# A change to a kernel

A Trainium2 kernel in Tile. Each change is traced through the code before it is run; then its result is given, and at the end why.

## The inputs

From the reference program:

~~~python
D_MODEL = 1024
BATCH = 1
SEQ = 512
DEPTH = 1
MEM_LEN = 256
CONV_CH = 512
CONV_GROUPS = 8
CONV_WIDTH = 3
MOBA_HEADS = 8
MOBA_HEAD_DIM = 64
MOBA_WIDTH = MOBA_HEADS * MOBA_HEAD_DIM
MOBA_BLOCK = 256
MOBA_TOPK = 3
MOBA_QCHUNK = 16
MEM_HEADS = 4
MEM_HEAD_DIM = 128
MEM_WIDTH = MEM_HEADS * MEM_HEAD_DIM
N_BRANCH = 3
IN_SPLITS = [CONV_CH, CONV_CH, CONV_CH, MOBA_WIDTH, MOBA_WIDTH, MOBA_WIDTH, MEM_WIDTH,
             D_MODEL, D_MODEL, D_MODEL]
IN_COLS = sum(IN_SPLITS)
D_FF = 2816
FFN_CONV_WIDTH = 3
EPS = 1e-6
kernel_name = "hybrid_gated_conv_moba_memxattn_block"
_drawn_inputs = setup_inputs
def setup_inputs(seed: int = 0) -> dict:
    key = jax.random.key(seed)
    ks = jax.random.split(key, 24)
    nrm = lambda k, shape, scale: jax.random.normal(k, shape, jnp.float32) * scale
    D = D_MODEL
    return {
        "x": nrm(ks[0], (BATCH, SEQ, D), 1.0),
        "mem": nrm(ks[1], (BATCH, MEM_LEN, D), 1.0),
        "g_mix": 1.0 + nrm(ks[2], (D,), 0.02),
        "w_in": nrm(ks[3], (D, IN_COLS), D ** -0.5),
        "b_gate": nrm(ks[4], (N_BRANCH * D,), 0.02),
        "conv_w": nrm(ks[5], (CONV_WIDTH, CONV_CH), CONV_WIDTH ** -0.5),
        "conv_b": nrm(ks[6], (CONV_CH,), 0.02),
        "moba_q_gain": 1.0 + nrm(ks[7], (MOBA_HEAD_DIM,), 0.02),
        "moba_k_gain": 1.0 + nrm(ks[8], (MOBA_HEAD_DIM,), 0.02),
        "g_mem": 1.0 + nrm(ks[9], (D,), 0.02),
        "w_mem_kv": nrm(ks[10], (D, 2 * MEM_WIDTH), D ** -0.5),
        "memq_gain": 1.0 + nrm(ks[11], (MEM_HEAD_DIM,), 0.02),
        "memk_gain": 1.0 + nrm(ks[12], (MEM_HEAD_DIM,), 0.02),
        "w_br_conv": nrm(ks[13], (CONV_CH, D), CONV_CH ** -0.5),
        "w_br_moba": nrm(ks[14], (MOBA_WIDTH, D), MOBA_WIDTH ** -0.5),
        "w_br_mem": nrm(ks[15], (MEM_WIDTH, D), MEM_WIDTH ** -0.5),
        "w_o": nrm(ks[16], (D, D), D ** -0.5),
        "g_ffn": 1.0 + nrm(ks[17], (D,), 0.02),
        "w_up": nrm(ks[18], (D, 2 * D_FF), D ** -0.5),
        "ffn_conv_w": nrm(ks[19], (FFN_CONV_WIDTH, D_FF), FFN_CONV_WIDTH ** -0.5),
        "ffn_conv_b": nrm(ks[20], (D_FF,), 0.02),
        "w_down": nrm(ks[21], (D_FF, D), D_FF ** -0.5),
    }
def setup_inputs(seed=0):
    import zlib
    import numpy as np
    out = dict(_drawn_inputs(seed))
    spreads = {}
    factors = {'g_mix': 2.931,
     'b_gate': 8.0,
     'conv_b': 21.052,
     'moba_q_gain': 25.127,
     'moba_k_gain': 30.624,
     'g_mem': 8.0,
     'memq_gain': 8.0,
     'memk_gain': 8.0,
     'g_ffn': 14.063,
     'ffn_conv_b': 19.57}
    for name, (base, spread) in spreads.items():
        noise = np.random.default_rng([zlib.crc32(name.encode()), seed]).standard_normal(out[name].shape)
        drawn = base * np.exp(spread * noise) if base else spread * noise
        out[name] = __import__('jax').numpy.asarray(drawn.astype(out[name].dtype))
    for name, factor in factors.items():
        out[name] = (out[name] * factor).astype(out[name].dtype)
    return out
~~~

## The kernel

This version passes the check below.

~~~python
from contextlib import ExitStack
import concourse.bass as bass
import concourse.bass_isa as bass_isa
import concourse.tile as tile
from concourse import mybir
from concourse._compat import with_exitstack
F32 = mybir.dt.float32
FR = mybir.dt.float32r
AF = mybir.ActivationFunctionType
ALU = mybir.AluOpType
RED = bass_isa.ReduceOp
AX = mybir.AxisListType
P = 128
S = 512
D = 1024
KD = D // P
ML = 256
NF = 22
EPS = 1e-6
NEG = -3.0e38
LOOK = 2
AHEAD = 5
NWARM = 16
FAST = frozenset(range(6, 21))
LEAD = 7
SPILL = (14, 15, 16, 17)
PLAN = """
x0 c0 c1 x1 c2 x2 q0 q1 x0 c0 c1 Q0 x1 c2 Q1 c3 x3 x4 q2 c4 x2 q1 c3 Q2 q3 x5 x6 c5 q4 x7 x3 Q3
x4 q2 c4 Q4 q3 x5 Q5 q5 q6 q7 x6 c5 Q6 q4 x7 q5 q6 q7 m0 m1 m2 m3 c6 m4 m5 m6 m7 R0 R0 m0 R0 R0
m1 R0 c7 m2 m3 c6 R0 R0 R0 R0 R0 m4 m5 m6 m7 c7 n0 n1 n2 n3 Q7 Q7 c8 c8 n4 n5 n6 n7 s0 s1 K0 K1
c9 c9 s2 s3 N0 c10 h0 N0 c10 N0 h0 N0 h0 N0 K2 c11 h1 c11 N0 h1 h1 K3 c12 h2 c12 N0 h2 N0 h2 N0
K0 K1 V0 V1 c13 h3 c13 h3 h3 V2 V3 K2 K3 c14 h4 c14 h4 h4 V4 V5 c15 h5 c15 h5 h5 V6 V7 N0 c16 h6
c16 h6 h6 C0 h7 h7 h7
"""
VEC = {}
_c = 0
for _n, _w in (
    ("g_mix", 8), ("g_mem", 8), ("g_ffn", 8), ("b_gate", 24),
    ("conv_w", 12), ("conv_b", 4),
    ("q_gain", 1), ("k_gain", 1), ("mq_gain", 1), ("mk_gain", 1),
    ("f_w", 66), ("f_b", 22),
):
    VEC[_n] = (_c, _w)
    _c += _w
NVEC = _c
T_B, T_C, T_X, T_Q, T_K, T_V, T_QM, T_G = 0, 4, 8, 12, 16, 20, 24, 28
def weight_units():
    u = []
    def inner(m, c, nk):
        u.extend((m, k, c) for k in range(nk))
    def outer(m, cs, nk):
        u.extend((m, k, c) for k in range(nk) for c in cs)
    outer("w_in", range(T_QM, T_QM + 4), KD)
    for c in range(4):
        inner("w_mem_kv", c, KD)
    outer("w_mem_kv", range(4, 8), KD)
    for c in range(4):
        for t in (T_C, T_X, T_B):
            inner("w_in", t + c, KD)
    for p in range(4):
        if p == 3:
            outer("w_in", range(T_V, T_V + 4), KD)
        inner("w_in", T_Q + p, KD)
        inner("w_in", T_K + p, KD)
    for g, m, ahead in ((0, "w_br_conv", 0), (2, "w_br_mem", 0), (1, "w_br_moba", AHEAD)):
        n = max(ahead, 1)
        for j in range(n):
            inner("w_in", T_G + 8 * g + j, KD)
        for j in range(8):
            inner(m, j, 4)
            if n + j < 8:
                inner("w_in", T_G + 8 * g + n + j, KD)
    outer("w_o", range(4), KD)
    for c in range(4, 8):
        inner("w_o", c, KD)
    outer("w_up", (0, NF, 1, NF + 1), KD)
    for f in range(2, NF):
        if f in FAST:
            for ks in (range(4), range(4, KD)):
                for c in (f, NF + f):
                    u.extend(("w_up", k, c) for k in ks)
        else:
            inner("w_up", f, KD)
            inner("w_up", NF + f, KD)
    outer("w_down", range(4), NF)
    for c in range(4, 8):
        inner("w_down", c, NF)
    return u
def piece_sizes(n):
    s = [2, 2, 4]
    while sum(s) < n:
        s.append(min(8, n - sum(s)))
    return s
@with_exitstack
def layer_kernel(ctx: ExitStack, tc: tile.TileContext, xT, memT, vecs, ws, outT):
    nc = tc.nc
    units = weight_units()
    sizes = piece_sizes(len(units))
    cp = ctx.enter_context(tc.tile_pool(name="cp", bufs=1))
    wp = ctx.enter_context(tc.tile_pool(name="wp", bufs=3))
    tp = ctx.enter_context(tc.tile_pool(name="tp", bufs=8))
    ps = ctx.enter_context(tc.tile_pool(name="ps", bufs=1, space=bass.MemoryType.PSUM))
    hp = ctx.enter_context(tc.tile_pool(name="hp", bufs=16))
    mp = ctx.enter_context(tc.tile_pool(name="mp", bufs=8))
    ctx.enter_context(tc.manual_schedule(engines={mybir.EngineType.PE}))
    mid = ctx.enter_context(ExitStack())
    cm = mid.enter_context(tc.tile_pool(name="cm", bufs=1))
    count = [0]
    def nm(s):
        count[0] += 1
        return f"{s}_{count[0]}"
    tmps = [0]
    def tmp(n=S, dt=F32):
        i = tmps[0]
        if i is not None:
            tmps[0] = (i + 1) % 10
            if i >= 8:
                return cm.tile([P, n], dt, tag="tmp", name=nm("tmp"), bufs=2)
        return tp.tile([P, n], dt, tag="tmp", name=nm("tmp"), bufs=8)
    PSB = {"acc": 4, "s": 2, "m": 2}
    def bank(tag="acc"):
        return ps.tile([P, 512], F32, tag=tag, name=nm(tag), bufs=PSB[tag])
    warm = cm.tile([P, ML], FR, name="warm")
    nc.vector.memset(warm.bitcast(F32), 0.0)
    vec = cp.tile([P, NVEC], F32, name="vec")
    nc.scalar.dma_start(vec, vecs)
    def V(name, i=0):
        c = VEC[name][0] + i
        return vec[:, c : c + 1]
    nc.scalar.preload_act_table_set("natural_log_exp_and_others")
    eps = cp.tile([P, 1], F32, name="eps")
    nc.vector.memset(eps, EPS)
    half_b = cp.tile([P, 24], F32, name="half_b")
    tasks = []
    clock = [0]
    def spawn(gen, delay=0):
        tasks.append([clock[0] + delay, gen])
    def advance():
        clock[0] += 1
        for t in list(tasks):
            if t[0] <= clock[0]:
                try:
                    t[0] = clock[0] + next(t[1])
                except StopIteration:
                    tasks.remove(t)
    st = {"u": 0, "left": 0, "off": 0, "loaded": 0, "dram": 0, "cut": 0, "use": 0, "n": 0, "look": 0}
    raws, cuts = {}, {}
    def load_piece():
        i = st["loaded"]
        if i >= len(sizes):
            return
        n = sizes[i]
        raw = wp.tile([P, 8 * P], F32, tag="raw", name=nm("raw"), bufs=3)
        d0 = st["dram"]
        nc.sync.dma_start(
            raw[:, : n * P], ws[d0 : d0 + n * P * P].rearrange("(p c) -> p c", p=P)
        )
        st["dram"] = d0 + n * P * P
        raws[i] = raw
        st["loaded"] = i + 1
    def cut_steps():
        i = st["cut"]
        if i >= len(sizes):
            return
        while st["loaded"] <= i:
            load_piece()
        m = sizes[i] * P
        raw = raws.pop(i)
        hi = wp.tile([P, 8 * P], FR, tag="hi", name=nm("hi"), bufs=3)
        lo = wp.tile([P, 8 * P], FR, tag="lo", name=nm("lo"), bufs=3)
        nc.scalar.activation(hi[:, :m], raw[:, :m], AF.Copy)
        st["cut"] = i + 1
        yield
        nc.vector.tensor_sub(lo[:, :m], raw[:, :m], hi[:, :m].bitcast(F32))
        cuts[i] = (hi, lo)
    def cut_piece():
        for _ in cut_steps():
            pass
    def take(want, n=1):
        for i in range(n):
            assert units[st["u"] + i] == want[i], (units[st["u"] + i], want[i])
        if st["left"] == 0:
            i = st["use"]
            st["use"] = i + 1
            while st["cut"] <= min(i + st["look"], len(sizes) - 1):
                cut_piece()
            while st["loaded"] < min(st["cut"] + 2, len(sizes)):
                load_piece()
            cuts.pop(i - 1, None)
            st["left"], st["off"] = sizes[i], 0
        assert st["left"] >= n
        hi, lo = cuts[st["use"] - 1]
        o = st["off"] * P
        st["off"] += n
        st["left"] -= n
        st["u"] += n
        return hi[:, o : o + n * P], lo[:, o : o + n * P]
    def passed(n):
        st["n"] += n
        while st["n"] >= 4:
            st["n"] -= 4
            advance()
    def mm3(out, l, r, start, stop):
        nc.tensor.matmul(out, l[0], r[0], start=start, stop=False)
        nc.tensor.matmul(out, l[1], r[0], start=False, stop=False)
        nc.tensor.matmul(out, l[0], r[1], start=False, stop=stop)
    def split_steps(dst, src, scale=None):
        hi, lo = dst
        if scale is None:
            nc.scalar.activation(hi, src, AF.Copy)
            yield
            nc.vector.tensor_sub(lo, src, hi.bitcast(F32))
        else:
            nc.scalar.activation(hi, src, AF.Copy, scale=scale)
            yield
            nc.vector.scalar_tensor_tensor(
                lo, src, scale, hi.bitcast(F32), op0=ALU.mult, op1=ALU.subtract
            )
    def split(dst, src, scale=None):
        for _ in split_steps(dst, src, scale):
            pass
    def proj_inner(mat, col, rhs, tag="acc"):
        out = bank(tag)
        nk = len(rhs)
        for k in range(nk):
            mm3(out, take([(mat, k, col)]), rhs[k], k == 0, k == nk - 1)
            if k < nk - 1:
                passed(1)
        return out
    def proj_outer(mat, cols, rhs, tags):
        outs = [bank(t) for t in tags]
        nk = len(rhs)
        for k in range(nk):
            for o, c in zip(outs, cols):
                mm3(o, take([(mat, k, c)]), rhs[k], k == 0, k == nk - 1)
            if k < nk - 1:
                passed(len(cols))
        return outs
    def small(n):
        return tp.tile([P, n], F32, tag=f"ty{n}", name=nm("ty"), bufs=6)
    def fold(dst, src, op):
        nc.vector.tensor_reduce(
            dst, src.rearrange("p (b i) -> p b i", i=32), axis=AX.X, op=op, apply_transpose=True
        )
    def spread(dst, src):
        n = src.shape[-1]
        nc.vector.transpose(
            dst.rearrange("p (b i) -> p b i", i=32),
            src.unsqueeze(2).to_broadcast([src.shape[0], n, 32]),
        )
    def join_steps(part, op, width=P, act=True):
        def shift(n):
            swap = small(part.shape[-1])
            for a in range(0, P, n):
                dst, src = swap[a : a + n, :], part[a ^ n : (a ^ n) + n, :]
                if act:
                    nc.scalar.activation(dst, src, AF.Copy)
                else:
                    nc.vector.tensor_copy(dst, src)
            return swap
        if width == P:
            swap = shift(64)
            yield
            nc.vector.tensor_tensor(part, part, swap, op=op)
            yield
        swap = shift(32)
        yield
        nc.vector.tensor_tensor(part, part, swap, op=op)
    def join(part, op, width=P):
        for _ in join_steps(part, op, width):
            pass
    def root_steps(w, v):
        s = small(v.shape[-1])
        nc.scalar.activation(s, v, AF.Ln, bias=eps)
        nc.scalar.activation(s, s, AF.Exp, scale=-0.5)
        yield
        nc.vector.scalar_tensor_tensor(w, v, EPS, s, op0=ALU.add, op1=ALU.mult)
        yield
        nc.vector.scalar_tensor_tensor(w, w, -0.5, s, op0=ALU.mult, op1=ALU.mult)
        yield
        nc.vector.scalar_tensor_tensor(w, w, 1.5, s, op0=ALU.add, op1=ALU.mult)
    def inv_root(v):
        w = small(v.shape[-1])
        for _ in root_steps(w, v):
            pass
        return w
    def row_steps(out, w, mean):
        part = small(mean.shape[-1] // 32)
        fold(part, mean, ALU.add)
        yield
        yield from join_steps(part, ALU.add, act=False)
        yield
        yield from root_steps(w, part)
        yield
        spread(out, w)
    def head_norm(q, gain, wait):
        n = q.shape[-1]
        sq = tmp()[:, :n]
        nc.scalar.activation(sq, q, AF.Square, scale=P ** -0.5)
        part = small(n // 32)
        fold(part, sq, ALU.add)
        join(part, ALU.add)
        r = inv_root(part)
        yield wait
        rows = tmp()[:, :n]
        spread(rows, r)
        nc.vector.scalar_tensor_tensor(q, q, gain, rows, op0=ALU.mult, op1=ALU.mult)
    yp = mid.enter_context(tc.tile_pool(name="yp", bufs=8))
    att = mid.enter_context(ExitStack())
    vp = att.enter_context(tc.tile_pool(name="vp", bufs=8))
    sp = att.enter_context(tc.tile_pool(name="sp", bufs=2))
    start = ExitStack()
    start.enter_context(
        tc.manual_schedule(
            engines={
                mybir.EngineType.DVE, mybir.EngineType.Activation, mybir.EngineType.SP
            }
        )
    )
    xr, mraw, xs = [], [], []
    def load_x(k):
        xr.append(mp.tile([P, S], F32, tag="mj", name=nm("xr")))
        nc.sync.dma_start(xr[k], xT[:, k, :])
    def load_mem(k):
        mr = vp.tile([P, 2, ML], F32, tag="v", name=nm("mr"))
        nc.sync.dma_start(mr, memT[:, k : k + 2, :])
        mraw.extend([mr[:, 0, :], mr[:, 1, :]])
    for step in "xwwxwxxwxxwxxmwmmm":
        if step == "x":
            load_x(len(xr))
        elif step == "w":
            load_piece()
        else:
            load_mem(len(mraw))
    ss_x = vp.tile([P, S], F32, tag="v", name="ss_x")
    rb = cm.tile([P, S], F32, name="rb")
    spots = [("st", 9)] * 8 + [("ph", 4)] * 3 + [("pl", 4)] * 3 + [("S", 2)] * 2
    spots = iter(spots)
    def spot():
        tag, n = next(spots)
        return sp.tile([P, 1280 if tag == "S" else S], FR, tag=tag, name=nm("xs"), bufs=n)[:, :S]
    junk = bank("s")
    for _ in range(NWARM):
        nc.tensor.matmul(junk[:, :ML], warm[:, :P], warm, start=True, stop=True)
    ss_m = sp.tile([P, ML], F32, tag="mb", name="ss_m", bufs=2)
    rmb = sp.tile([P, ML], F32, tag="mb", name="rmb", bufs=2)
    rmw = cp.tile([P, 8], F32, name="rmw")
    rmcol = cp.tile([P, 2], F32, name="rmcol")
    qacc = [bank("acc") for _ in range(4)]
    mh, hx, qm_n, kk, km, vm = ([] for _ in range(6))
    def x_split(k):
        xs.append((spot(), spot()))
        yield from split_steps(xs[k], xr[k], V("g_mix", k))
    def m_split(k):
        t = yp.tile([P, 2 * ML], FR, tag="yb", name=nm("mh"), bufs=8)
        mh.append((t[:, :ML], t[:, ML:]))
        yield from split_steps(mh[k], mraw[k], V("g_mem", k))
    def x_square(k):
        t = tmp() if k else ss_x
        nc.scalar.activation(t, xr[k], AF.Square, scale=D ** -0.5)
        yield
        if k:
            nc.vector.tensor_add(ss_x, ss_x, t)
    def m_square(k):
        t = tmp()[:, :ML] if k else ss_m
        nc.scalar.activation(t, mraw[k], AF.Square, scale=D ** -0.5)
        if k:
            nc.gpsimd.tensor_add(ss_m, ss_m, t)
        yield
    def q_scale(i):
        q = yp.tile([P, S], F32, tag="yr", name=nm("qmn"), bufs=7)
        nc.vector.tensor_mul(q, qacc[i], rb)
        qm_n.append(q)
        yield
    def h_steps(k):
        hl = tuple(hp.tile([P, S], FR, tag="h", name=nm("h")) for _ in range(2))
        nc.vector.scalar_tensor_tensor(
            xr[k], xr[k], V("g_mix", k), rb, op0=ALU.mult, op1=ALU.mult
        )
        yield
        hx.append(hl)
        yield from split_steps(hl, xr[k])
    def qm(k):
        for c in range(4):
            if k == KD - 1 and c == 2:
                yield
            mm3(qacc[c], take([("w_in", k, T_QM + c)]), xs[k], k == 0, k == KD - 1)
        yield
    def mem_k(c):
        acc = bank("s" if c < 2 else "acc")
        for k in range(KD):
            mm3(acc[:, :ML], take([("w_mem_kv", k, c)]), mh[k], k == 0, k == KD - 1)
        kk.append(tmp()[:, :ML])
        yield
        nc.scalar.activation(kk[c], acc[:, :ML], AF.Copy)
    vacc = []
    def mem_v(k):
        if k == 0:
            vacc.extend(bank("acc") for _ in range(2))
        w = take([("w_mem_kv", k, 4 + c) for c in range(4)], 4)
        for t in range(2):
            l = tuple(a[:, t * P : (t + 1) * P] for a in mh[k])
            mm3(vacc[t], l, w, k == 0, k == KD - 1)
        yield
    first = []
    def conv_c(i):
        first.append(proj_inner("w_in", T_C, xs))
        yield
    begin = {
        "x": x_split, "m": m_split, "q": x_square, "n": m_square, "h": h_steps,
        "c": lambda i: cut_steps(), "Q": qm, "K": mem_k, "V": mem_v, "C": conv_c, "s": q_scale,
        "R": lambda i: row_steps(rb, small(16), ss_x), "N": lambda i: row_steps(rmb, rmw, ss_m),
    }
    steps = {}
    for step in PLAN.split():
        if step not in steps:
            steps[step] = begin[step[0]](int(step[1:]))
        next(steps[step], None)
    st["look"] = LOOK
    start.close()
    nc.vector.tensor_scalar_mul(
        half_b, vec[:, VEC["b_gate"][0] : VEC["b_gate"][0] + 24], 0.5
    )
    def mem_values():
        for a in range(4):
            r = slice(32 * a, 32 * a + 32)
            nc.scalar.activation(rmcol[r, :], rmw[r, a:8:4], AF.Copy)
        for t in range(2):
            hl = tuple(vp.tile([P, S], FR, tag="v", name=nm("vm")) for _ in range(2))
            split(hl, vacc[t], rmcol[:, t : t + 1])
            vm.append(hl)
        yield 1
    spawn(mem_values(), 1)
    def mem_key(i):
        t = vp.tile([P, 2 * ML], FR, tag="v", name=nm("km"))
        hl = (t[:, :ML], t[:, ML : 2 * ML])
        km.append(hl)
        nc.vector.tensor_mul(kk[i], kk[i], rmb)
        yield from head_norm(kk[i], V("mk_gain"), 2)
        split(hl, kk[i])
    for i in range(4):
        spawn(mem_key(i), 2 + 4 * i)
    y_mem = []
    def mem_head(i):
        qh = (
            sp.tile([P, S], FR, tag="st", name=nm("qmh"), bufs=9),
            sp.tile([P, S], FR, tag="st", name=nm("qml"), bufs=9),
        )
        yield from head_norm(qm_n[i], V("mq_gain"), 4)
        split(qh, qm_n[i])
        yield 4
        sb = sp.tile([P, 1280], F32, tag="S", name=nm("S"), bufs=2)
        for t in range(2):
            acc = bank("s")
            l = tuple(a[:, t * P : (t + 1) * P] for a in km[i])
            mm3(acc, l, qh, True, True)
            nc.scalar.activation(sb[:, t * S : (t + 1) * S], acc, AF.Copy)
        mx = tmp()
        nc.vector.tensor_max(mx, sb[:, :S], sb[:, S : 2 * S])
        mb = sp.tile([P, S], F32, tag="mb", name=nm("mb"), bufs=2)
        nc.gpsimd.partition_all_reduce(mb, mx, P, RED.max)
        pr = []
        for t in range(2):
            a = sb[:, t * S : (t + 1) * S]
            nc.vector.tensor_sub(a, a, mb)
            nc.scalar.activation(a, a, AF.Exp, scale=128.0 ** -0.5)
            hl = tuple(
                sp.tile([P, S], FR, tag=g, name=nm(g), bufs=4) for g in ("ph", "pl")
            )
            split(hl, a)
            pr.append(hl)
        nc.vector.tensor_add(mx, sb[:, :S], sb[:, S : 2 * S])
        part = small(16)
        fold(part, mx, ALU.add)
        join(part, ALU.add)
        nc.vector.reciprocal(part, part)
        yield 6
        acc = bank("m")
        for t in range(2):
            l = tuple(a[:, i * P : (i + 1) * P] for a in vm[t])
            mm3(acc, l, pr[t], t == 0, t == 1)
        y = yp.tile([P, S], F32, tag="yr", name=nm("ymem"), bufs=7)
        s = tmp()
        spread(s, part)
        nc.vector.tensor_mul(y, acc, s)
        y_mem.append(y)
    for i in range(4):
        spawn(mem_head(i), 1 + 7 * i)
    def conv3(u, w, b):
        t = tmp()
        nc.scalar.activation(t, u[:, 0:S], AF.Identity, bias=b, scale=w[0])
        nc.vector.scalar_tensor_tensor(t, u[:, 1 : S + 1], w[1], t, op0=ALU.mult, op1=ALU.add)
        nc.vector.scalar_tensor_tensor(t, u[:, 2 : S + 2], w[2], t, op0=ALU.mult, op1=ALU.add)
        return t
    y_conv = []
    for c in range(4):
        src = xs if c == 0 else hx
        cc = tmp()
        if c == 0:
            nc.vector.tensor_mul(cc, first[0], rb)
            nc.vector.tensor_mul(cc, cc, rb)
        else:
            nc.scalar.activation(cc, proj_inner("w_in", T_C + c, src), AF.Copy)
        passed(1)
        acc = proj_inner("w_in", T_X + c, src)
        u = tp.tile([P, S + 2], F32, tag="u", name=nm("u"), bufs=2)
        nc.gpsimd.memset(u[:, 0:2], 0.0)
        nc.vector.tensor_mul(u[:, 2 : S + 2], acc, cc)
        t = conv3(u, [V("conv_w", 4 * i + c) for i in range(3)], V("conv_b", c))
        passed(1)
        acc = proj_inner("w_in", T_B + c, src)
        if c == 0:
            nc.vector.tensor_mul(t, t, rb)
        nc.vector.tensor_mul(t, acc, t)
        hl = tuple(yp.tile([P, S], FR, tag="yb", name=nm("yc"), bufs=8) for _ in range(2))
        split(hl, t)
        y_conv.append(hl)
        passed(1)
    qkn = [[None, None] for _ in range(4)]
    def halves(j):
        return slice(64 * j, 64 * j + 64), slice(64 - 64 * j, 128 - 64 * j)
    def pair(p):
        part = small(32)
        for i, first in enumerate((T_Q, T_K)):
            t = mp.tile([P, S], F32, tag="mj", name=nm("qkn"))
            qkn[p][i] = t
            acc = proj_inner("w_in", first + p, hx)
            nc.scalar.activation(t, acc, AF.Copy)
            sq = tmp()
            nc.scalar.activation(sq, acc, AF.Square, scale=64.0 ** -0.5)
            fold(part[:, 16 * i : 16 * i + 16], sq, ALU.add)
            passed(1)
        join(part, ALU.add, 64)
        r = inv_root(part)
        for i, gain in enumerate(("q_gain", "k_gain")):
            rows = tmp()
            spread(rows, r[:, 16 * i : 16 * i + 16])
            t = qkn[p][i]
            nc.vector.scalar_tensor_tensor(t, t, V(gain), rows, op0=ALU.mult, op1=ALU.mult)
    vt = []
    def values():
        accs = [bank("acc") for _ in range(4)]
        for k in range(KD):
            w = take([("w_in", k, T_V + c) for c in range(4)], 4)
            for t in range(4):
                l = tuple(a[:, t * P : (t + 1) * P] for a in hx[k])
                mm3(accs[t], l, w, k == 0, k == KD - 1)
            if k < KD - 1:
                passed(4)
        for t in range(4):
            tiles = []
            for i in range(2):
                w = vp.tile([P, S], FR, tag="v", name=nm("v"))
                vw = w.rearrange("p (q b c) -> p q b c", q=2, b=4)
                src = accs[t][:, 256 * i : 256 * i + 256]
                src = src.rearrange("p (q j c) -> p q j c", q=2, j=2)
                with tc.high_priority():
                    split((vw[:, :, 0:4:3, :], vw[:, :, 1:3, :]), src)
                tiles.append(w)
            vt.append(tiles)
        passed(4)
    OFF = (0, 512, 896, 1152)
    pairs, qs = {}, {}
    def moba_head(h):
        p, j = divmod(h, 2)
        own, oth = halves(j)
        kn = qkn[p][1][own, :]
        if j == 0:
            qs[p] = tuple(
                sp.tile([P, S], FR, tag="st", name=nm(n), bufs=9)
                for n in ("qh", "ql", "qh", "ql")
            )
            split(qs[p][:2], qkn[p][0])
            for a, b in zip(qs[p][:2], qs[p][2:]):
                for dst, src in (
                    (b[own, :], a[oth, :]), (b[oth, :], a[oth, :]), (a[oth, :], a[own, :])
                ):
                    nc.sync.dma_start(dst.bitcast(F32), src.bitcast(F32))
        q_hi, q_lo = qs[p][2 * j : 2 * j + 2]
        k2 = sp.tile([P, S], FR, tag="st", name=nm("k2"), bufs=9)
        nc.scalar.activation(k2[own, :], kn, AF.Copy)
        nc.vector.tensor_sub(k2[oth, :], kn, k2[own, :].bitcast(F32))
        yield 5
        sb = sp.tile([P, 1280], F32, tag="S", name=nm("S"), bufs=2)
        for t in range(4):
            q0 = min(P * t, 256)
            n = S - q0
            acc = bank("s")
            l = k2[:, t * P : (t + 1) * P]
            nc.tensor.matmul(acc[:, :n], l, q_hi[:, q0:], start=True, stop=False)
            nc.tensor.matmul(acc[:, :n], l, q_lo[:, q0:], start=False, stop=True)
            w = S - P * t
            nc.scalar.activation(sb[:, OFF[t] : OFF[t] + w], acc[:, n - w : n], AF.Copy)
            dg = sb[:, OFF[t] : OFF[t] + P]
            nc.gpsimd.affine_select(
                dg, dg, pattern=[[1, P]], compare_op=ALU.is_ge, fill=NEG,
                base=0, channel_multiplier=-1,
            )
            if t == 1:
                yield 1
        mx = tmp()
        nc.vector.tensor_copy(mx[:, 0:P], sb[:, 0:P])
        nc.vector.tensor_max(mx[:, P:], sb[:, P:S], sb[:, OFF[1] : OFF[1] + 384])
        for t in (2, 3):
            c = slice(P * t, S)
            nc.vector.tensor_max(mx[:, c], mx[:, c], sb[:, OFF[t] : OFF[t] + S - P * t])
        mb = sp.tile([P, S], F32, tag="mb", name=nm("mb"), bufs=2)
        nc.gpsimd.partition_all_reduce(mb, mx, P, RED.max)
        acc = None
        for t in range(4):
            w = S - P * t
            q0 = min(P * t, 256)
            n = S - q0
            a = sb[:, OFF[t] : OFF[t] + w]
            nc.vector.tensor_sub(a, a, mb[:, P * t :])
            nc.scalar.activation(a, a, AF.Exp, scale=0.125)
        for t in range(4):
            w = S - P * t
            q0 = min(P * t, 256)
            n = S - q0
            a = sb[:, OFF[t] : OFF[t] + w]
            hl = tuple(
                sp.tile([P, S], FR, tag=g, name=nm(g), bufs=4) for g in ("ph", "pl")
            )
            if w < n:
                for b in hl:
                    nc.gpsimd.memset(b[:, : n - w].bitcast(F32), 0.0)
            split(tuple(b[:, n - w : n] for b in hl), a)
            if t > 0:
                c = slice(P * t, S)
                nc.vector.tensor_add(sb[:, c], sb[:, c], a)
            if t == 3:
                part = small(16)
                fold(part, sb[:, :S], ALU.add)
                join(part, ALU.add)
                nc.vector.reciprocal(part, part)
            if t in (1, 3):
                yield 6 if t == 1 else 1
            else:
                last = hl
                continue
            if acc is None:
                acc = bank("m")
            for i, x in ((t - 1, last), (t, hl)):
                c0 = 256 * (p % 2) + P * j
                l = vt[i][p // 2][:, c0 : c0 + P]
                i0 = min(P * i, 256)
                for b in x:
                    nc.tensor.matmul(
                        acc[:, i0:], l, b[:, : S - i0],
                        start=i == 0 and b is x[0], stop=i == 3 and b is x[1],
                    )
        if j == 0:
            y = yp.tile([P, S], F32, tag="yr", name=nm("ym"), bufs=7)
            pairs[p] = (y, tmp())
        y, lt = pairs[p]
        nc.scalar.activation(y[own, :], acc[oth, :], AF.Copy)
        nc.vector.tensor_add(y[own, :], y[own, :], acc[own, :])
        spread(lt[own, :], part[own, :])
        if j == 1:
            nc.vector.tensor_mul(y, y, lt)
    for p in range(4):
        if p == 3:
            values()
        pair(p)
        if p == 0:
            for h in range(8):
                spawn(moba_head(h), 11 + 76 * h // 10)
    merged = [None] * 8
    def gate(g, j, z):
        acc = proj_inner("w_in", T_G + 8 * g + j, hx)
        i = 8 * g + j
        nc.scalar.activation(z, acc, AF.Tanh, bias=half_b[:, i : i + 1], scale=0.5)
        passed(1)
    def branch(g, mat, y, last=None, zs=()):
        zs = list(zs)
        for j in range(8):
            if len(zs) == 0:
                zs.append(tmp())
                gate(g, 0, zs[0])
            z = zs[j]
            acc = proj_inner(mat, j, y)
            if merged[j] is None:
                merged[j] = mp.tile([P, S], F32, tag="mj", name=nm("mj"))
                nc.vector.scalar_tensor_tensor(
                    merged[j], z, 1.0, acc, op0=ALU.add, op1=ALU.mult
                )
            else:
                nc.vector.scalar_tensor_tensor(z, z, 1.0, acc, op0=ALU.add, op1=ALU.mult)
                nc.vector.tensor_add(merged[j], merged[j], z)
            if last is not None:
                last(j)
            passed(1)
            if len(zs) < 8:
                zs.append(tmp())
                gate(g, len(zs) - 1, zs[-1])
    def split_y(src):
        out = []
        for a in src:
            hl = tuple(yp.tile([P, S], FR, tag="yb", name=nm("yb"), bufs=8) for _ in range(2))
            split(hl, a)
            out.append(hl)
        return out
    branch(0, "w_br_conv", y_conv)
    branch(2, "w_br_mem", split_y(y_mem))
    zs = []
    for j in range(AHEAD):
        zs.append(yp.tile([P, S], F32, tag="yr", name=nm("z"), bufs=7) if j < 3 else tmp())
        gate(1, j, zs[j])
    while tasks:
        advance()
    y_moba = split_y([pairs[p][0] for p in range(4)])
    att.close()
    op = mid.enter_context(tc.tile_pool(name="op", bufs=16))
    xres = op.tile([P, KD, S], F32, tag="xres", name="xres", bufs=1)
    nc.sync.dma_start(xres, xT)
    mg = []
    def merged_done(j):
        hl = tuple(op.tile([P, S], FR, tag="mg", name=nm("mg")) for _ in range(2))
        split(hl, merged[j], 0.5)
        mg.append(hl)
    branch(1, "w_br_moba", y_moba, merged_done, zs)
    x2, h2 = [], []
    ss_2 = yp.tile([P, S], F32, tag="yr", name="ss_2", bufs=7)
    dp = ctx.enter_context(tc.tile_pool(name="dp", bufs=1, space=bass.MemoryType.DRAM))
    x2d = dp.tile([KD, P, S], F32, name="x2d")
    md = {f: dp.tile([P, S], F32, name=f"md{f}") for f in SPILL}
    def residual(acc, k):
        x = mp.tile([P, S], F32, tag="mj", name=nm("x2"))
        nc.vector.tensor_add(x, acc, xres[:, k, :])
        hl = tuple(hp.tile([P, S], FR, tag="h", name=nm("h2")) for _ in range(2))
        split(hl, x, V("g_ffn", k))
        nc.sync.dma_start(x2d[k], x)
        x2.append(x)
        h2.append(hl)
        if k == 0:
            nc.scalar.activation(ss_2, x, AF.Square, scale=D ** -0.5)
        else:
            sq = tmp()
            nc.scalar.activation(sq, x, AF.Square, scale=D ** -0.5)
            nc.vector.tensor_add(ss_2, ss_2, sq)
    for k, acc in enumerate(proj_outer("w_o", range(4), mg, ["acc"] * 4)):
        residual(acc, k)
    for c in range(4, 8):
        residual(proj_inner("w_o", c, mg, tag="s"), c)
    mid.close()
    tmps[0] = None
    H = S // 2
    KH = KD // 2
    fm = ctx.enter_context(tc.tile_pool(name="fm", bufs=NF - 8 - len(SPILL), reuse_waits="tile"))
    fast = ExitStack()
    fs = fast.enter_context(tc.tile_pool(name="fs", bufs=1, reuse_waits="tile"))
    r2b = fs.tile([P, 2 * S], F32, tag="sx", name="r2b", bufs=3)[:, :S]
    mf = {}
    def taps(f):
        return [V("f_w", NF * i + f) for i in range(3)], V("f_b", f)
    up = ExitStack()
    up.enter_context(
        tc.manual_schedule(
            engines={
                mybir.EngineType.DVE, mybir.EngineType.Activation, mybir.EngineType.SP,
                mybir.EngineType.Pool,
            }
        )
    )
    steps = []
    jobs = {}
    now = [-1]
    def at(i, job):
        jobs.setdefault(max(i, now[0] + 1), []).append(job)
    def later(gen, wait=1):
        def go():
            if next(gen, "end") is None:
                at(now[0] + 1, go)
        if wait:
            at(now[0] + wait, go)
        else:
            go()
    assert st["left"] == 0 and st["cut"] == st["use"] + 2 and st["loaded"] == st["cut"] + 2
    base = st["cut"]
    done = {-1}
    PLACES = 6
    ends = [-1, -1, -1, -1, 3, 7]
    wanted = []
    cutn = [0]
    n_up = 2 * (NF - 2) + 2
    def load_next():
        while st["loaded"] - base < n_up:
            i = st["loaded"]
            m = i - base
            if m % 2 == 0:
                pool, before, bufs = fs, m - 4 if m > 4 else -1, 2
            else:
                pool, before, bufs = wp, {3: -1, 5: -1, 7: 0, 9: 1}.get(m, m - 8), 1
                if m % 8 == 3:
                    pool = fs
            if before not in done:
                break
            if pool is fs:
                tag = ("ra", "rb")[m % 2]
                raw = fs.tile([P, 8 * P], F32, tag=tag, name=nm(tag), bufs=bufs)
                d0 = st["dram"]
                nc.sync.dma_start(raw, ws[d0 : d0 + 8 * P * P].rearrange("(p c) -> p c", p=P))
                st["dram"] = d0 + 8 * P * P
                raws[i] = raw
                st["loaded"] = i + 1
            else:
                load_piece()
    def raw_done(i):
        done.add(i)
        load_next()
    def place(n):
        i = cutn[0]
        cutn[0] = i + 1
        pool = fs if i % PLACES in (1, 2, 3) else wp
        return tuple(
            pool.tile([P, 8 * P], FR, tag=t, name=nm(t), bufs=3)[:, :n] for t in ("hi", "lo")
        )
    def cut_at(users, src, raw=None, by_dma=False, lead=LEAD, known=None):
        out = []
        def high():
            a = src()
            n = a.shape[-1]
            out.extend(place(n))
            nc.scalar.activation(out[0], a, AF.Copy)
            if not by_dma:
                return
            nc.scalar.activation(out[1], a, AF.Copy, scale=-1.0)
            for c in range(0, n, 4 * P):
                c = slice(c, c + 4 * P)
                nc.gpsimd.dma_start(out[1][:, c], a[:, c], accum_op=ALU.add)
            if raw is not None:
                raw_done(raw)
        def low():
            nc.vector.tensor_sub(out[1], src(), out[0].bitcast(F32))
            if raw is not None:
                raw_done(raw)
        def put(h):
            if known:
                known(h)
            at(h, high)
            if not by_dma:
                at(h + 1, low)
        wanted.append((users, lead, put))
        return out
    def cut_raw(i, users, by_dma=False, lead=LEAD):
        return cut_at(users, lambda: raws[base + i], i, by_dma, lead)
    def put_cuts():
        pos = {key: i for i, (key, _, _) in enumerate(steps)}
        asked = []
        for users, lead, put in wanted:
            p = [pos[u] for u in users]
            asked.append((min(p) - lead, max(p), put))
        h = 0
        for early, last, put in sorted(asked, key=lambda a: a[0]):
            h = max(h, early, ends[-PLACES] + 1)
            ends.append(last)
            put(h)
    def blocks(hl, k, n=1):
        return tuple(a[:, k * P : (k + n) * P] for a in hl)
    accs = []
    def outer_step(w, k, i):
        def go():
            if not accs:
                accs.extend(bank("acc") for _ in range(4))
            for j in (i, i + 1):
                mm3(accs[j], blocks(w, 4 * (k % 2) + j), h2[k], k == 0, k == KD - 1)
        return go
    at(0, lambda: nc.scalar.preload_act_table_set("natural_log_exp_and_others"))
    for i in range(4):
        users = [("o", k, j) for k in (2 * i, 2 * i + 1) for j in (0, 2)]
        w = list(cuts.pop(base - 2 + i)) if i < 2 else cut_raw(i - 2, users, lead=8)
        for o, k, j in users:
            steps.append(((o, k, j), outer_step(w, k, j), None))
    chain = row_steps(r2b, small(16), ss_2)
    def factors(n):
        for _ in range(n):
            next(chain, None)
    at(0, lambda: factors(6))
    at(1, lambda: factors(9))
    hn = [None] * KD
    def norm(k):
        nc.vector.scalar_tensor_tensor(
            x2[k], x2[k], V("g_ffn", k), r2b, op0=ALU.mult, op1=ALU.mult
        )
    def norm_split(k):
        hn[k] = tuple(hp.tile([P, S], FR, tag="h", name=nm("hn")) for _ in range(2))
        split(hn[k], x2[k])
    for k in range(KD):
        at(2 + k // 2, lambda k=k: norm(k))
        at(max(6 + k // 2, 2 * k + 2), lambda k=k: norm_split(k))
    def taps_of(f, u, b):
        ws, bias = taps(f)
        t = tmp()
        nc.scalar.activation(t, u[:, 0:S], AF.Identity, bias=bias, scale=ws[0])
        yield
        for i in (1, 2):
            nc.vector.scalar_tensor_tensor(
                t, u[:, i : S + i], ws[i], t, op0=ALU.mult, op1=ALU.add
            )
        yield
        nc.scalar.activation(t, t, AF.Silu)
        yield
        gate_up(f, b, t)
    def gate_up(f, b, t):
        if f in SPILL:
            nc.vector.tensor_mul(t, b, t)
            nc.sync.dma_start(md[f], t)
            mf[f] = None
            return
        n = sum(m is not None for m in mf.values())
        pool, tag = (fm, "mf") if n < NF - 8 - len(SPILL) else (mp, "mj")
        m = pool.tile([P, S], F32, tag=tag, name=nm("mf"))
        nc.vector.tensor_mul(m, b, t)
        mf[f] = m
    us = [tp.tile([P, S + 2], F32, tag="u", name=nm("u"), bufs=2) for _ in range(2)]
    for u in us:
        nc.gpsimd.memset(u[:, 0:2], 0.0)
    def padded():
        us.append(us.pop(0))
        return us[-1]
    def first_pairs():
        for f in range(2):
            u, b = padded(), tmp()
            nc.vector.tensor_mul(u[:, 2 : S + 2], accs[2 * f], r2b)
            nc.vector.tensor_mul(b, accs[2 * f + 1], r2b)
            later(taps_of(f, u, b), 0)
    at(16, first_pairs)
    sums = [[] for _ in range(4)]
    raw_sums = {}
    def sum_rows(k):
        if k % 2 == 0:
            raw_sums[k] = [tmp() for _ in range(4)]
        top, low, c = x2[k], x2[k + KH], slice(H * (k % 2), H * (k % 2) + H)
        t1, t2, t3, t4 = (r[:, c] for r in raw_sums[k & ~1])
        nc.vector.tensor_sub(t1, top[:, H:], top[:, :H])
        nc.vector.tensor_sub(t2, low[:, H:], t1)
        yield
        nc.vector.tensor_sub(t3, low[:, H:], top[:, H:])
        nc.vector.tensor_sub(t4, low[:, :H], t2)
    def sum_split(k, n):
        hl = tuple(fs.tile([P, S], FR, tag="t", name=nm("t"), bufs=16) for _ in range(2))
        split(hl, raw_sums[k][n])
        sums[n].extend(tuple(a[:, H * i : H * i + H] for a in hl) for i in range(2))
    for k in range(KH):
        later_at = 24 + 8 * (k // 2) + 2 * (k % 2)
        at(later_at, lambda k=k: later(sum_rows(k), 0))
    for k in range(0, KH, 2):
        for n in range(4):
            at(28 + 4 * k + n, lambda k=k, n=n: sum_split(k, n))
    def rows(k0, c0):
        return [tuple(a[:, c0 : c0 + H] for a in hn[k]) for k in range(k0, k0 + KH)]
    def plain_pair(f):
        tags = ("acc", "acc") if f % 2 else ("s", "m")
        ws, bias = taps(f)
        box = {}
        def mms(w, h, j):
            def go():
                if j == 0:
                    box[h] = bank(tags[h])
                for k in (2 * j, 2 * j + 1):
                    mm3(box[h], blocks(w, k), hn[k], k == 0, k == KD - 1)
            return go
        def conv():
            acc, t = box[0], tmp()
            box["t"] = t
            nc.scalar.activation(t, acc, AF.Identity, bias=bias, scale=ws[2])
            yield
            for i in (1, 2):
                nc.vector.scalar_tensor_tensor(
                    t[:, i:], acc[:, : S - i], ws[2 - i], t[:, i:], op0=ALU.mult, op1=ALU.add
                )
            yield
            nc.scalar.activation(t, t, AF.Silu)
        for h in range(2):
            users = [(f, h, j) for j in range(4)]
            by_dma = f < min(FAST) and (h == 1 or f < 4)
            w = cut_raw(2 * (f - 2) + 2 + h, users, by_dma, LEAD + 4 if by_dma else LEAD)
            after = (lambda: later(conv(), 0), lambda: gate_up(f, box[1], box["t"]))[h]
            for j in range(4):
                steps.append(((f, h, j), mms(w, h, j), after if j == 3 else None))
    def fast_pair(f):
        tags = ("acc",) * 3 if f % 2 else ("s", "m", "s")
        i1 = 2 * (f - 2) + 2
        n = KH * P
        q = {}
        def sums_1():
            r1, r2 = raws[base + i1], raws[base + i1 + 1]
            q["sx"] = fs.tile([P, 2 * n], F32, tag="sx", name=nm("sx"), bufs=3)
            nc.vector.tensor_sub(q["sx"][:, n:], r1[:, :n], r1[:, n:])
            nc.gpsimd.dma_start(r1[:, n:], r2[:, n:], accum_op=ALU.add)
        def sums_2():
            nc.vector.tensor_sub(q["sx"][:, :n], raws[base + i1 + 1][:, n:], q["sx"][:, n:])
        def sums_4():
            sx = q["sx"]
            nc.vector.tensor_sub(sx[:, :n], raws[base + i1 + 1][:, :n], sx[:, :n])
        def use(*names):
            return [(f, p) for p in names]
        w2 = cut_raw(i1 + 1, use("P4", "P2"), by_dma=True, lead=LEAD + 3)
        w1 = cut_at(
            use("P1", "P5"), lambda: raws[base + i1], i1, lead=LEAD - 1,
            known=lambda h: at(h - 6, sums_1),
        )
        wx = cut_at(use("P6", "P7"), lambda: q["sx"], known=lambda h: at(h - 2, sums_2))
        w4 = cut_at(use("P3"), lambda: q["sx"][:, :n], known=lambda h: at(h - 2, sums_4))
        def go(name, l, o, r, tag=None):
            def mms():
                if tag:
                    q[name] = bank(tag)
                for k in range(KH):
                    w = blocks(l, o + k)
                    for x, (a, b) in enumerate(
                        ((w[0], r()[k][0]), (w[1], r()[k][0]), (w[0], r()[k][1]))
                    ):
                        nc.tensor.matmul(
                            q[name][:, :H], a, b, start=bool(tag) and k == 0 and x == 0,
                            stop=k == KH - 1 and x == 2, skip_group_check=not tag,
                        )
            return mms
        def p1_done():
            q["v"] = tmp()
            nc.scalar.activation(q["v"][:, :H], q["y"][:, :H], AF.Copy)
        def p6_done():
            nc.scalar.activation(q["v"][:, H:], q["y"][:, :H], AF.Copy)
        def p7_done():
            q["b"] = tmp()
            nc.scalar.activation(q["b"][:, H:], q["y"][:, :H], AF.Copy)
            at(now[0] + 1, lambda: nc.vector.tensor_add(
                q["b"][:, H:], q["w"][:, :H], q["b"][:, H:]
            ))
        def p4_done():
            nc.scalar.activation(q["b"][:, :H], q["y"][:, :H], AF.Copy)
        def p2_done():
            q["u"] = padded()
            nc.vector.tensor_add(q["u"][:, 2 : H + 2], q["x"][:, :H], q["v"][:, :H])
        def p3_done():
            nc.vector.tensor_add(q["u"][:, H + 2 :], q["w"][:, :H], q["v"][:, H:])
            later(taps_of(f, q["u"], q["b"]), 0)
        return {
            "P1": (go("y", w1, 0, lambda: rows(0, 0), tags[0]), p1_done),
            "P5": (go("w", w1, KH, lambda: sums[0], tags[1]), None),
            "P6": (go("y", wx, 0, lambda: sums[1]), p6_done),
            "P7": (go("y", wx, KH, lambda: sums[2]), p7_done),
            "P4": (go("y", w2, KH, lambda: sums[3]), p4_done),
            "P2": (go("x", w2, 0, lambda: rows(KH, 0), tags[2]), p2_done),
            "P3": (go("w", w4, 0, lambda: rows(KH, H)), p3_done),
        }
    for f in range(2, min(FAST)):
        plain_pair(f)
    between = [steps.pop(), steps.pop()]
    run = sorted(FAST)
    for f in run:
        these = fast_pair(f)
        def step(name, who=None):
            who = who or these
            return ((f if who is these else f - 1, name), *who[name])
        steps.extend((step("P1"), step("P5")))
        steps.append(between.pop() if f == run[0] else step("P4", before))
        steps.append(step("P6"))
        if f > run[0]:
            steps.append(step("P2", before))
        steps.append(between.pop() if f == run[0] else step("P3", before))
        steps.append(step("P7"))
        before = these
    steps.extend((step("P2"), step("P4"), step("P3")))
    end = len(steps)
    last = [cut_raw(n_up - 2 + i, [("end", i)]) for i in range(2)]
    steps.extend(((("end", i // 4), None, None) for i in range(8)))
    put_cuts()
    del steps[end:]
    load_next()
    while jobs or now[0] < end - 1:
        now[0] += 1
        for job in jobs.pop(now[0], ()):
            job()
        if now[0] < end:
            _, go, after = steps[now[0]]
            go()
            if after:
                after()
    up.close()
    fast.close()
    i = base + n_up - 2
    cuts.update({i: tuple(last[0]), i + 1: tuple(last[1])})
    st.update(u=st["u"] + 8 * (2 * NF - 2), use=i, cut=i + 2, look=1)
    conv_acc = proj_inner("w_up", NF - 1, hn, tag="s")
    ws_, bias = taps(NF - 1)
    t = tmp()
    nc.scalar.activation(t, conv_acc, AF.Identity, bias=bias, scale=ws_[2])
    for i in (1, 2):
        nc.vector.scalar_tensor_tensor(
            t[:, i:], conv_acc[:, : S - i], ws_[2 - i], t[:, i:], op0=ALU.mult, op1=ALU.add
        )
    nc.scalar.activation(t, t, AF.Silu)
    gate_up(NF - 1, proj_inner("w_up", 2 * NF - 1, hn, tag="m"), t)
    st["look"] = LOOK
    fd = ctx.enter_context(tc.tile_pool(name="fd", bufs=2 * NF - 16, reuse_waits="tile"))
    mlp = []
    for f in SPILL:
        mf[f] = fd.tile([P, S], F32, tag="mf", name=nm("mf"), bufs=len(SPILL))
        nc.sync.dma_start(mf[f], md[f])
    for f in range(NF):
        pool, tag = (fd, "m") if f < NF - 8 else (hp, "h")
        hl = tuple(pool.tile([P, S], FR, tag=tag, name=nm("m")) for _ in range(2))
        split(hl, mf[f])
        mlp.append(hl)
    def stream(c):
        x = tmp()
        nc.sync.dma_start(x, x2d[c])
        return x
    def finish(acc, c, o, cols=slice(0, S)):
        nc.vector.tensor_add(o[:, cols], acc[:, cols], o[:, cols])
        nc.sync.dma_start(outT[c * P : (c + 1) * P, cols], o[:, cols])
    outs = [stream(c) for c in range(4)]
    for c, acc in enumerate(proj_outer("w_down", range(4), mlp, ["acc"] * 4)):
        finish(acc, c, outs[c])
    for c in range(4, 7):
        o = stream(c)
        finish(proj_inner("w_down", c, mlp, tag="s"), c, o)
    parts = [(bank(), slice(0, S // 2)), (bank(), slice(S // 2, S))]
    head = NF - 8
    o = stream(7)
    ws = []
    for k in range(NF):
        ws.append(take([("w_down", k, 7)]))
        if k < head:
            for acc, cols in parts:
                mm3(acc[:, cols], ws[k], tuple(a[:, cols] for a in mlp[k]), k == 0, False)
    for acc, cols in parts:
        for k in range(head, NF):
            mm3(acc[:, cols], ws[k], tuple(a[:, cols] for a in mlp[k]), False, k == NF - 1)
        finish(acc, 7, o, cols)
def kernel(**inputs):
    import numpy as np
    import concourse.bacc as bacc
    from concourse.bass_utils import run_bass_kernel_spmd
    a = {n: np.asarray(v) for n, v in inputs.items()}
    def chunks(v):
        return v.reshape(-1, P).T
    vec = np.concatenate(
        [
            chunks(a["g_mix"]), chunks(a["g_mem"]), chunks(a["g_ffn"]), chunks(a["b_gate"]),
            chunks(a["conv_w"].reshape(-1)), chunks(a["conv_b"]),
            np.tile(a["moba_q_gain"], 2)[:, None], np.tile(a["moba_k_gain"], 2)[:, None],
            a["memq_gain"][:, None], a["memk_gain"][:, None],
            chunks(a["ffn_conv_w"].reshape(-1)), chunks(a["ffn_conv_b"]),
        ],
        axis=1,
    )
    units = weight_units()
    ws = np.empty(len(units) * P * P, np.float32)
    pos = u = 0
    for n in piece_sizes(len(units)):
        dst = ws[pos : pos + n * P * P].reshape(P, n, P)
        for i in range(n):
            m, k, c = units[u + i]
            dst[:, i, :] = a[m][k * P : (k + 1) * P, c * P : (c + 1) * P]
        pos += n * P * P
        u += n
    def chan_major(v):
        return v[0].T.reshape(KD, P, -1).transpose(1, 0, 2)
    arrays = {
        "xT": chan_major(a["x"]), "memT": chan_major(a["mem"]), "vecs": vec, "ws": ws,
    }
    arrays = {n: np.ascontiguousarray(v) for n, v in arrays.items()}
    nc = bacc.Bacc("TRN2", target_bir_lowering=False, num_devices=1)
    args = [
        nc.dram_tensor(n, v.shape, mybir.dt.from_np(v.dtype), kind="ExternalInput").ap()
        for n, v in arrays.items()
    ]
    args.append(nc.dram_tensor("outT", (D, S), F32, kind="ExternalOutput").ap())
    with tile.TileContext(nc, schedule_with_timeline_sim=True) as tc:
        layer_kernel(tc, *args)
    r = run_bass_kernel_spmd(nc, [arrays], core_ids=[0])
    return np.ascontiguousarray(r.results[0]["outT"].T)[None]
~~~

## The check

Each version is built for the chip and then run in the instruction-level simulator with its race detector on. The run must end, and the outputs must be finite and agree with the reference within bounds. A version can fail by a data race, a semaphore race, a deadlock, NaN or inf, wrong values, a read of memory that it has not written, or a refusal by the build. The simulator fills memory that was never written with NaN and refuses most reads of bytes that still belong to an earlier tile. Tile gives a tile its slot at its first write; tiles of one tag take their slots in the order in which the code first writes them, while other ready work may be reordered; a deadlock over slots is found when the kernel is built.

## Change 1, to the kernel above

~~~diff
--- before.py
+++ after.py
@@ -20,7 +20,7 @@
 NEG = -3.0e38
 LOOK = 2
 AHEAD = 5
-NWARM = 16
+NWARM = 20
 FAST = frozenset(range(6, 21))
 LEAD = 7
 SPILL = (14, 15, 16, 17)
@@ -122,11 +122,14 @@
         return ps.tile([P, 512], F32, tag=tag, name=nm(tag), bufs=PSB[tag])
     warm = cm.tile([P, ML], FR, name="warm")
     nc.vector.memset(warm.bitcast(F32), 0.0)
+    head = VEC["g_mix"][1]
+    vec0 = cp.tile([P, head], F32, name="vec0")
+    nc.scalar.dma_start(vec0, vecs[:, :head])
     vec = cp.tile([P, NVEC], F32, name="vec")
-    nc.scalar.dma_start(vec, vecs)
+    nc.scalar.dma_start(vec[:, head:], vecs[:, head:])
     def V(name, i=0):
         c = VEC[name][0] + i
-        return vec[:, c : c + 1]
+        return (vec0 if c < head else vec)[:, c : c + 1]
     nc.scalar.preload_act_table_set("natural_log_exp_and_others")
     eps = cp.tile([P, 1], F32, name="eps")
     nc.vector.memset(eps, EPS)
@@ -150,7 +153,10 @@
         if i >= len(sizes):
             return
         n = sizes[i]
-        raw = wp.tile([P, 8 * P], F32, tag="raw", name=nm("raw"), bufs=3)
+        if i < 3:
+            raw = hp.tile([P, S], F32, tag="h", name=nm("raw"))
+        else:
+            raw = wp.tile([P, 8 * P], F32, tag="raw", name=nm("raw"), bufs=3)
         d0 = st["dram"]
         nc.sync.dma_start(
             raw[:, : n * P], ws[d0 : d0 + n * P * P].rearrange("(p c) -> p c", p=P)
@@ -325,7 +331,7 @@
         mr = vp.tile([P, 2, ML], F32, tag="v", name=nm("mr"))
         nc.sync.dma_start(mr, memT[:, k : k + 2, :])
         mraw.extend([mr[:, 0, :], mr[:, 1, :]])
-    for step in "xwwxwxxwxxwxxmwmmm":
+    for step in "xwwxwxwxxwxxwxmmmm":
         if step == "x":
             load_x(len(xr))
         elif step == "w":
~~~

### Trace

1. The hunks, in order.
- Hunk 1: `NWARM` goes from 16 to 20, so four more warm-up matmuls write `junk[:, :ML]` (PSUM tag "s").
- Hunk 2: a new tile `vec0` [128, 8] fp32 in `cp`, loaded from `vecs[:, :8]`. `vec` is now loaded only in columns 8 and up. `V` reads `vec0` when c < 8. A new, earlier assignment to `head` enters `layer_kernel`.
- Hunk 3: raw weight pieces 0, 1, 2 take [128, 512] fp32 tiles from pool `hp`, tag "h" (16 slots), in place of `wp` tag "raw" (3 slots).
- Hunk 4: the load order string changes, which reorders DMAs on the SP queue (tags "mj", "h", "raw", "v").

2. Warm-up. Each matmul has `start=True, stop=True`, reads `warm`, which `nc.vector.memset` wrote, and nobody reads `junk`. Four more change only time.

3. Who reads `vec[:, 0:8]`, now never written? `VEC["g_mix"]` is (0, 8), so `head` = 8. `V("g_mix", k)` gives c = 0..7 and goes to `vec0`, written whole by `dma_start(vec0, vecs[:, :head])`. `V("g_mem", 0)` gives c = 8, the first column of the second DMA. The only direct read of `vec` is `vec[:, VEC["b_gate"][0] : ... + 24]`, columns 24..47, inside the loaded part. Both DMAs are fp32 to fp32 without cast, on the ACT queue, with a contiguous last dimension: 128 rows of 32 B, and 128 rows of 148 × 4 = 592 B (NVEC = 156). Every reader finds written bytes.

4. Does the name `head` get rebound? `V` is a closure, so it reads `head` when it is called. Near the end stands `head = NF - 8` = 14, in the same scope. After that line come `stream(7)`, `take`, `mm3` and `finish`. `stream` uses `tmp` and `x2d`; `finish` uses `outT`; neither calls `V`. `take` may call `cut_piece` and `load_piece`, which have no `V`. `passed` is not called there, and `while tasks: advance()` emptied the task list long before. The last `V` call is `taps(NF - 1)`, earlier, with `head` still 8. The rebinding reaches no caller.

5. Do the pieces fit the smaller tile? `piece_sizes` starts with [2, 2, 4]. The DMA writes `raw[:, : n * P]`: 256, 256 and 512 columns, against a width of 512. Piece 3 has n = 8 and takes the `wp` branch. `cut_steps` reads `raw[:, :m]` with m = `sizes[i] * P`, the same 256, 256, 512. Each tile is 2048 B per partition, the size of the existing [128, 512] float32r tiles of "h", so `hp` does not grow. DMA destination and the ACT and DVE reads see the tile as fp32, as before.

6. Slots of tag "h", by first write. Raw 0, 1, 2 take three of 16. They are freed once `c0`, `c1`, `c2` have run both steps (Copy to `hi`, `tensor_sub` to `lo`), within the first 23 PLAN entries; piece 2's subtract is the second `c2`, at "x4 q2 c4 x2 q1 c3" minus one: the entries are `c2` (fifth) and no later `c2`.

7. Step 6 needs correcting: the count of `c2` must be taken exactly. Line 1 reads "x0 c0 c1 x1 c2 x2 q0 q1 x0 c0 c1 Q0 x1 c2 Q1 ...". `c2` stands at entry 5 and again at entry 14, just before `Q1`. All three raws are thus last read by entry 14. `hx` then takes 16 tiles (h0..h7, two each), the 4th to 19th of the tag; the 17th to 19th (low of h6, both of h7) need the slots of raw 0, 1, 2. Those slots wait only on cuts issued some 150 entries earlier, which depend on nothing of `hx`. Do kept references hold the slots? `raws.pop(i)` removes them, and release follows the accessors. Later users of "h" (`h2`, `hn`, `mlp`) each still find 16 slots in total; `h2` needs `hx` freed and `hn[k]` needs `h2` freed, with the same counts as before. The pool has no `reuse_waits="tile"`, and with a fixed rotation every tile is merely shifted by three: tile n reuses the slot of tile n − 16 of the sequence, so `h2[k]` still follows `hx[k]` and `hn[k]` follows `h2[k]`. No cycle forms here.

8. The load string. Old: 8 x, 6 w, 4 m. New "xwwxwxwxxwxxwxmmmm": x at positions 1, 4, 6, 8, 9, 11, 12, 14 (eight), w at 2, 3, 5, 7, 10, 13 (six), m four. So `st["loaded"]` = 6 after it, as before, and `xr` has 8 and `mraw` 8 entries. Pieces 0..2 sit in "h" and pieces 3..5 fill the three "raw" slots, so none of these six loads waits for a slot. In the old code pieces 3..5 waited on the cuts of 0..2 while standing ahead of x loads on SP. For these six loads the change removes slot waits and adds none. `load_x` uses `len(xr)` and `load_mem` uses `len(mraw)`, so indices do not depend on position.

9. Tag "raw" afterwards. Piece 6 is loaded at `c6` or by `take` (`loaded < cut + 2`). At `Q0`, `cut` = 3, so the bound is 5 < 6: no load. At `Q2`, piece 2 opens (use 2), `cut` = 5, bound 7: piece 6 is loaded and needs the slot of piece 3. The second `c3` stands just before `Q2`, so its last reader is already issued. At `Q3`, `cut` = 6, bound 8: piece 7 needs the slot of piece 4, whose second `c4` is issued three entries after `Q3`, on DVE; that subtract needs only raw 4, its `hi` and a `lo` slot, none of them behind piece 7 on SP. Was this different before? Piece i reused the slot of piece i − 3 then, and does now, since dropping exactly three tiles keeps the rotation modulo 3. The waits from piece 6 on are the old ones.

10. The hand-scheduled up phase. `load_next` decides by `m = i - base` and the table `{3: -1, 5: -1, 7: 0, 9: 1}`. `base = st["cut"]` is unchanged, since no count of loads, cuts or uses moved. The assert `st["loaded"] == st["cut"] + 2` sees the same state. The "raw" slot of each `wp` piece is the same modulo 3, as step 9 showed.

11. Space. `vec0` adds 32 B per partition to `cp`; nothing else grows. The full total depends on allocator padding and pool stacking that the printed lines do not give, so no sum is formed; growth is one small tile.

12. Ordering of new accesses. `vec0` is DMA-written and read by ACT (`scale=`) and DVE (scalar operand); the raws in "h" are DMA-written, read by ACT and DVE, then overwritten by the ACT and DVE splits of h6 and h7. The kernel holds no explicit semaphore; Tile derives these waits from the tile accesses. The two `vec` DMAs write different tiles and read disjoint columns.

13. Weighing. No fault was found: no unwritten read (step 3), no effect of the rebinding (step 4), no overrun (step 5), no slot cycle (steps 7 to 10). The riskiest new access is piece 2's load into the 512-wide "h" tile, closed by `s = [2, 2, 4]` with `if i < 3`, and the reuse of those slots by h6 and h7, closed by the second `c0`, `c1`, `c2` in PLAN. A small risk remains of a refusal for 32 B of space or for mixed dtypes in one tag; mixed dtypes under one tag occur already in tag "v" (`mr` fp32, `vm` float32r). The version is expected to pass.

Verdict before the run: it passes the check (chance of passing: 88 in 100).

### Result

The version passed the check. It also gave the right result on a Trainium2 chip.

## Why change 1 passed

A near version deadlocked:

~~~text
DeadlockException: Deadlock detected!
Tile tmp_189_896 (needed by I-897, InstActivation from kernel.py::302) is waiting for a slot of tag 'tmp' of pool 'cm' (bufs=2); all of that tag's slots are held by tmp_110_542, tmp_95_483.
Tile u_909_4533 (needed by I-4535, InstMemset from kernel.py::921) is waiting for a slot of tag 'u' of pool 'tp' (bufs=2); all of that tag's slots are held by u_253_1193, u_295_1385.
Tile hi_287_1318 (needed by I-1320, InstActivation from kernel.py::174) is waiting for a slot of tag 'hi' of pool 'wp' (bufs=3); all of that tag's slots are held by hi_237_1098, hi_243_1140, hi_267_1235.
[cut]
~~~

From that version to this one:

~~~diff
--- before.py
+++ after.py
@@ -154,5 +154,8 @@
             return
         n = sizes[i]
-        raw = tmp() if i < 3 else wp.tile([P, 8 * P], F32, tag="raw", name=nm("raw"), bufs=3)
+        if i < 3:
+            raw = hp.tile([P, S], F32, tag="h", name=nm("raw"))
+        else:
+            raw = wp.tile([P, 8 * P], F32, tag="raw", name=nm("raw"), bufs=3)
         d0 = st["dram"]
         nc.sync.dma_start(
~~~

The weak place is where raw pieces 0 to 2 get their slots. The rule comes from the code: `tmp()` is one counter modulo 10, and `if i >= 8` sends a tile to `cm` with `bufs=2`. With `hp.tile(..., tag="h")` that counter is untouched. q1..q7 and n1..n7 take 14 calls, so `kk.append(tmp()[:, :ML])` gets indices 4, 5, 6, 7, all in `tp`. The three "h" slots are last read by the second `c0`, `c1`, `c2`, long before h6 and h7 need them.

The near version's `raw = tmp() if i < 3` adds three calls, so `kk` gets 7, 8, 9, 0, and `kk[1]`, `kk[2]` hold both `cm` slots (likely tmp_95_483 and tmp_110_542). Counted on, the `sq = tmp()` of `head_norm` in `mem_key(1)` lands on index 8; its Square is likely I-897 on tmp_189_896. `kk[1]` is freed only after `split(hl, kk[1])`, which needs that Square. `kk[2]` is freed only by its split into `km[2]`, which follows `km[1]` in tag "v" by the check's first-write order. Neither slot returns. The waits on "u" and "hi" likely follow from this one. The same `mem_key` lines stand in the passing kernel, protected by `kk` lying in `tp`.

The trace in hindsight. Steps 5, 7 and 8 decided it; no step noted that `tmps` stays untouched.

False steps:
- 6: "no later `c2`": it recurs at entry 14, as step 7 corrected.
- 8: "pieces 3..5 ... ahead of x loads": piece 5 (position 15) preceded only mem loads.
- 9: "At `Q2`, piece 2 opens": piece 2 opens at `Q1`, piece 3 at `Q2`. "At `Q3` ... piece 7": `left` is 4 there, so nothing loads; piece 7 loads at `Q4`, after the second `c4`.

Steps 7, 9 and 10 assumed a fixed slot rotation, a guess about the builder. The result settles step 13's doubts on space and mixed dtypes in "h".

To carry over. When a change takes new tiles from a helper that rotates over pools by a call counter, recount which pool each later long-lived tile lands in, and check that a small pool is not filled by tiles whose last reader needs another slot of it. When the tiles come from another tag instead, find their last readers and the first tiles that need those slots.
